# A change to a kernel

A Trainium2 kernel in Tile. Each change is traced through the code before it is run; then its result is given, and at the end why.

## The inputs

From the reference program:

~~~python
D_MODEL = 1024
BATCH = 1
SEQ = 512
DEPTH = 1
HG_HEADS = 8
HG_DK = 128
HG_DV = D_MODEL // HG_HEADS
HG_CHUNK = 32
NSA_HEADS = 8
NSA_GROUPS = 2
NSA_REP = NSA_HEADS // NSA_GROUPS
NSA_DK = 128
NSA_DV = 128
CMP_BLOCK = 32
CMP_STRIDE = 16
CMP_HIDDEN = 128
SLC_BLOCK = 64
SLC_TOPK = 16
WINDOW = 512
Q_BLOCK = 64
FORCE_SCORE = 1e4
REL_BUCKETS = 32
REL_MAX_DIST = 128
N_GROUPS = 4
EXP_PER_GROUP = 8
N_EXPERTS = N_GROUPS * EXP_PER_GROUP
TOPK_IN_GROUP = 2
D_EXPERT = D_MODEL // 2
MOE_BLOCK = 128
ALPHA = (2 * DEPTH) ** 0.25
BETA = (8 * DEPTH) ** -0.25
SPLITS = (HG_HEADS * HG_DK, HG_HEADS * HG_DK, HG_HEADS * HG_DV, HG_HEADS * HG_DV,
          NSA_HEADS * NSA_DK,
          NSA_GROUPS * NSA_DK, NSA_GROUPS * NSA_DV,
          NSA_GROUPS * NSA_DK, NSA_GROUPS * NSA_DV,
          NSA_GROUPS * NSA_DK, NSA_GROUPS * NSA_DV,
          3 * NSA_HEADS, D_MODEL, D_MODEL)
D_IN = sum(SPLITS)
CHUNK = 64
N_MIXERS = 4
N_HEADS = 16
HEAD_DIM = D_MODEL // N_HEADS
def setup_inputs(seed=0):
    out = dict(first_inputs(seed))
    for name, value in second_inputs(seed + 1).items():
        if name != "x":
            out[name + "_2"] = value
    return out
def setup_inputs(seed=0):
    import zlib
    import numpy as np
    out = dict(_drawn_inputs(seed))
    spreads = {}
    factors = {'b_in': 5.6,
     'hg_lb_logits': 4.167,
     'hg_norm_w': 4.765,
     'cmp_pos_k': 8.0,
     'cmp_w1_k': 3.786,
     'cmp_b1_k': 64.0,
     'cmp_w2_k': 4.246,
     'cmp_pos_v': 6.76,
     'cmp_b1_v': 34.875,
     'rel_bias': 3.037,
     'router_grp_b': 22.815,
     'router_exp_b': 16.789}
    for name, (base, spread) in spreads.items():
        noise = np.random.default_rng([zlib.crc32(name.encode()), seed]).standard_normal(out[name].shape)
        drawn = base * np.exp(spread * noise) if base else spread * noise
        out[name] = __import__('jax').numpy.asarray(drawn.astype(out[name].dtype))
    for name, factor in factors.items():
        out[name] = (out[name] * factor).astype(out[name].dtype)
    return out
~~~

## The kernel

This version passes the check below. Parts that the changes do not touch are left out, as marked.

~~~python
import math
from contextlib import ExitStack, contextmanager
import numpy as np
import concourse.bass as bass
import concourse.tile as tile
from concourse import mybir
from concourse.masks import make_identity
F32 = mybir.dt.float32
F32R = mybir.dt.float32r
BF = mybir.dt.bfloat16
I32 = mybir.dt.int32
U8 = mybir.dt.uint8
# ... lines 13 to 18 left out
def AP(t, off, ap):
    return bass.AP(tensor=t.tensor, offset=t.offset + off, ap=ap)
# ... lines 21 to 25 left out
    def tile(self, shape, dtype, **kw):
        size = 4 * math.prod(shape[1:])
        n = self.least or (64 if size >= 512 else None)
        return self.pool.tile(shape, dtype, align_bytes=n, **kw)
# ... lines 30 to 33 left out
def consts(g, pool, wpool):
    nc = g.nc
    g.ident = pool.tile([128, 128], F32, name="ident")
# ... lines 37 to 46 left out
        self.tiles, self.h = tiles, h
# ... lines 48 to 54 left out
    def load(self, a, b, src, queue=None):
# ... lines 56 to 72 left out
    def get(self, a, b, src, queue=None):
        return self.split(self.load(a, b, src, queue), a, b)
def mm3(nc, ps, terms):
    n = len(terms)
    for i, (lh, ll, rh, rl) in enumerate(terms):
        nc.tensor.matmul(ps, lh, rh, start=(i == 0), stop=False)
        nc.tensor.matmul(ps, lh, rl, start=False, stop=False)
        last = nc.tensor.matmul(ps, ll, rh, start=False, stop=(i == n - 1))
# ... lines 81 to 84 left out
        for ps, t in zip(pss, terms):
# ... lines 86 to 89 left out
def split(g, hi, lo, src, tmp=None):
    g.nc.scalar.activation(hi, src, AF.Copy)
    g.nc.vector.tensor_tensor(lo, src, hi.bitcast(F32), op=ALU.subtract)
# ... lines 93 to 96 left out
    nc.scalar.activation(junk, x, AF.Square, accum_out=ss)
# ... lines 98 to 105 left out
        ps = [pp.tile([128, 4, 128], F32, name="tps", tag=t, bufs=b) for t, b in ptags[:8 - k0]]
# ... lines 107 to 117 left out
NOV = 16
SWAP, EARLY = 8, 4
def layer_norm_stats(g, pool, x, tag):
    nc = g.nc
    st = pool.tile([128, 2, 6], F32, name=tag + "st", tag=tag + "st", bufs=2)
# ... lines 123 to 149 left out
def route_state(g, pool):
    nc = g.nc
    r = g.route = G()
    r.row = pool.tile([128, 2, 4], F32, name="row")
# ... lines 154 to 157 left out
    r.at = pool.tile([128, 32], I32, name="at")
    r.obase = pool.tile([128, 1], F32, name="obase")
    r.pidx = iota(g, pool, [128, 1], [[0, 1]], "pidx", 1)
class Front:
    def __init__(self, g, pool, work, pp, ptags, x1d, cols, mods, w_rg, w_re, b_rg, b_re):
        nc = g.nc
        self.g, self.pool, self.work, self.pp, self.ptags, self.x1d = g, pool, work, pp, ptags, x1d
# ... lines 165 to 201 left out
        g, pool, pp = self.g, self.work, self.pp
# ... lines 203 to 212 left out
    def stats(self, i, x, total):
# ... lines 214 to 217 left out
        nc.scalar.activation(junk, x, AF.Square, bias=mv[:, 0:1], accum_out=mv[:, 1:2])
# ... lines 219 to 221 left out
    def high(self, i, x, n):
# ... lines 223 to 225 left out
        nc.scalar.activation(g.nhi[:, i], n, AF.Copy)
# ... lines 227 to 233 left out
def router(g, f, pp, ptag, pbufs):
# ... lines 235 to 238 left out
    def first_max(src, n, name):
        m = rp.tile([128, 4], F32, name=name + "m")
        nc.vector.tensor_reduce(m, src, axis=AX.X, op=ALU.max)
        d = rp.tile([128, 4, n], F32, name=name + "d")
        nc.vector.tensor_tensor(d, src, m[:, :, None].to_broadcast([128, 4, n]), op=ALU.subtract)
# ... lines 244 to 262 left out
    for j, oh in enumerate((oh1, oh2)):
# ... lines 264 to 292 left out
    nc.vector.tensor_reduce(r.row, OH, axis=AX.X, op=ALU.add)
    def rest(pool):
        x, ok, dx = (rp.tile([128, 1], F32, name=n) for n in ("swx", "swo", "swd"))
        le, at = gt[:, :, 0], gt[:, :, 1]
# ... lines 297 to 304 left out
        nc.vector.tensor_scalar(at, r.iot[:, 0:32], x, None, op0=ALU.is_equal)
        nc.vector.scalar_tensor_tensor(at, r.iot[:, 0:32], float(SWAP), at, op0=ALU.is_equal, op1=ALU.subtract)
        nc.vector.tensor_scalar(dx, dx, -1.0, None, op0=ALU.mult)
        nc.vector.scalar_tensor_tensor(at, at, dx, r.iot[:, 0:32], op0=ALU.mult, op1=ALU.add)
        nc.vector.tensor_copy(r.at, at)
# ... lines 310 to 314 left out
        for q, first in enumerate((x64, 64.0 * SWAP)):
            nc.vector.tensor_scalar(ro, r.row, first, None, op0=ALU.subtract)
# ... lines 317 to 319 left out
        nc.vector.scalar_tensor_tensor(r.row, ro, dx, r.row, op0=ALU.mult, op1=ALU.add)
        nc.vector.tensor_scalar(x64, ok, -64.0, 64.0, op0=ALU.mult, op1=ALU.add)
        nc.vector.tensor_scalar(ro, r.row, 2047.5, None, op0=ALU.is_gt)
        nc.vector.scalar_tensor_tensor(r.row, ro, x64, r.row, op0=ALU.mult, op1=ALU.add)
        nc.vector.tensor_copy(r.rowi, r.row)
# ... lines 325 to 347 left out
class Stream:
    def __init__(self, g, w1, w3, w2):
        self.g, self.w, self.raws, self.ring, self.n, self.regs = g, (w1, w3, w2), {}, [], 0, {}
    def add(self, kind, n):
        self.ring += [(kind, n)] * n
    def place(self, own=False):
        while True:
            kind, n = self.ring[self.n % len(self.ring)]
            self.n += 1
            if not (own and isinstance(kind, str)):
                return kind, n
    def alloc(self):
        pool, n = self.place(True)
        return pool.tile([128, 2048], F32, tag="xraw", name="xraw", bufs=n)
    def at(self, e):
        if e not in self.regs:
            r = self.g.route
            self.regs[e] = self.g.nc.values_load(r.at[0:1, e:e + 1], engines=[mybir.EngineType.SP], min_val=0, max_val=31,
                                                 skip_runtime_bounds_check_because="a permutation of 0 .. 31")
        return self.regs[e]
    def fetch(self, e, j, h):
        if (e, j, h) in self.raws:
            return
        w = self.w[j][e:e + 1] if e < EARLY else self.w[j][bass.ds(self.at(e), 1)]
        v = w.rearrange("e (p h k) n -> (e h) p (k n)", p=128, h=2)[h]
        sync, ws = self.g.nc.sync, self.g.ws
        kind, n = self.place()
        if kind == "parts":
            t = [ws.pool.tile([128, 1024], F32, tag=x, name=x + "raw", bufs=ws.nhi) for x in ("whi", "wlo")]
            for q in range(2):
                self.last = sync.dma_start(t[q], v[:, 1024 * q:1024 * q + 1024])
        else:
            u = (ws.raw(1, 2048)[:, 0] if kind == "raw" else
                 kind.tile([128, 2048], F32, tag="xraw", name="xraw", bufs=n))
            self.last = sync.dma_start(u, v)
            t = [u[:, 0:1024], u[:, 1024:2048]]
        self.raws[e, j, h] = t
UP = ((0, 0), (1, 0), (0, 1), (1, 1))
def t2_early(g, pool, w1, w3, w2):
    st = g.stream = Stream(g, w1, w3, w2)
    st.add(pool, 5)
    st.add("raw", g.ws.nraw)
    st.order = [x for e in range(4) for x in [(e, j, h) for j, h in UP] + [(e - 1, 2, h) for h in range(2) if e]]
    while st.n < len(st.ring):
        st.fetch(*st.order.pop(0))
def t2_ahead(g):
    st = g.stream
    for n in LATE:
        st.add(g.es2.enter_context(sbuf(g.tc, name="t2late%d" % n, bufs=1, side="right", reuse_waits="tile")), n)
    st.add("parts", g.ws.nhi)
    st.lraw = st.alloc()
    while st.n < len(st.ring):
        st.fetch(*st.order.pop(0))
def t2(g, yscr, x1d, g2, ln2g_, ln2b_, ahead):
    nc, tc, ws, r, st = g.nc, g.tc, g.ws, g.route, g.stream
    alloc, raws = st.alloc, st.raws
    es = g.es2
    with es:
        pp = es.enter_context(tc.tile_pool(name="t2p", bufs=1, space=PSUM))
        ee = es.enter_context(ExitStack())
        eg = ee.enter_context(sbuf(tc, name="t2g", bufs=1, side="right"))
        def gather(nblk, base, between=None):
            n = nblk * 64
            rb = eg.tile([128, 2, 4], F32, name="rb", tag="rb", bufs=2)
            if isinstance(base, int):
                nc.vector.tensor_scalar(rb, r.row, float(-base), None, op0=ALU.add)
            else:
                nc.vector.tensor_scalar(rb, r.row, base, None, op0=ALU.subtract)
            oh = eg.tile([128, 4, n], F32R, name="oh", tag="oh%d" % nblk, bufs=1)
            for i in range(4):
                o1 = eg.tile([128, 256], F32, name="o1", tag="o1", bufs=1)[:, :n]
                nc.vector.tensor_scalar(o1, r.iot[:, :n], rb[:, 0, i:i + 1], None, op0=ALU.is_equal)
                last = nc.vector.scalar_tensor_tensor(oh[:, i], r.iot[:, :n], rb[:, 1, i:i + 1], o1,
                                                      op0=ALU.is_equal, op1=ALU.add)
            if between is not None:
                with tc.issue_after(last.ins):
                    between()
            xg = eg.tile([128, 8 * nblk, 64], F32, name="xg", tag="xg%d" % nblk, bufs=2 if nblk > 1 else 1)
            def step(s):
# ... lines 427 to 434 left out
                for k in range(8 // nblk):
                    dst, src = xg[:, 8 * s + k * nblk:8 * s + k * nblk + nblk], ps[:, k * nblk:k * nblk + nblk]
                    sc, sh = (g.cols2[:, q, 8 // nblk * s + k:8 // nblk * s + k + 1] for q in range(2))
                    if k % 2:
                        nc.vector.tensor_scalar(dst, src, sc, sh, op0=ALU.mult, op1=ALU.add)
                    else:
                        nc.scalar.activation(dst, src, AF.Identity, scale=sc, bias=sh)
            return xg.rearrange("p (k b) n -> p k b n", b=nblk), step
        def up(xs, raw, together=True):
            pss = [pp.tile([128, 512], F32, name="A", tag="A", bufs=3) for _ in xs]
# ... lines 445 to 454 left out
            for ps in pss:
                ts.append(ep.tile([128, 4, 128], F32, name="ab", tag="ab", bufs=2))
                nc.scalar.copy(ts[-1], ps.rearrange("q (p f) -> q f p", f=4))
            return ts
        def act(t):
            gt = pp.tile([128, 4, 128], F32, name="gt", tag="gt", bufs=1)
            for f in range(4):
                nc.tensor.transpose(gt[:, f], t[:, f], g.ident)
# ... lines 463 to 466 left out
        def down(sgs, raw, stores):
            yps = [pp.tile([128, 512], F32, name="yp", tag="yp", bufs=2) for _ in sgs]
            for h in range(2):
                w = raw(2, h)
                for yp, sg in zip(yps, sgs):
                    for ff in range(2):
                        f = 2 * h + ff
                        for nh in range(2):
                            nc.tensor.matmul(yp[64 * nh:64 * nh + 64], sg[:, f], w[ff][:, 512 * nh:512 * nh + 512],
                                             start=(f == 0), stop=(f == 3))
            for yp, store in zip(yps, stores):
# ... lines 478 to 481 left out
                else:
                    for nh in range(2):
                        p = slice(64 * nh, 64 * nh + 64)
                        nc.vector.tensor_tensor(store[:, 512 * nh:512 * nh + 512], yp[p], g2t[p], op=ALU.mult)
        def indirect_weights(ebcol, t):
# ... lines 487 to 490 left out
            ix = ep.tile([128, 2], I32, name="ix", tag="ix", bufs=2)
            nc.vector.tensor_copy(ix, ixf)
            def one(j, h):
                wv = st.w[j].rearrange("e (p h k) n -> (e p h) (k n)", p=128, h=2)
                nc.gpsimd.indirect_dma_start(out=t, out_offset=None, in_=wv,
                                             in_offset=bass.IndirectOffsetOnAxis(ap=ix[:, h:h + 1], axis=0))
# ... lines 497 to 508 stand in the diff
                return raws.pop((e, j, h))
            return get
        def feed(e):
            q, b = e // 4, e % 4
            if e == SWAP - 2:
                xgs[None], step = gather(1, 2048)
                step(0)
            if q == 7:
                return
            if b == 0:
                xgs[q + 1], xgs["step"] = gather(4, (e + 4) * 64)
# ... lines 520 to 528 stand in the diff
                for j, t in enumerate((o1, oh[:, i])):
                    nc.vector.tensor_scalar(t, r.iot[:, 0:128], rb[:, j, i:i + 1], r.c[:, j, i:i + 1],
                                            op0=ALU.is_equal, op1=ALU.mult)
                nc.vector.tensor_tensor(oh[:, i], o1, oh[:, i], op=ALU.add)
            ps = pp.tile([128, 4, 128], F32, name="ohp", tag="gps", bufs=2)
            for i in range(4):
                nc.tensor.transpose(ps[:, i], oh[:, i], g.ident)
# ... lines 536 to 548 stand in the diff
            for i in range(4):
                if i % 2 == 0:
# ... lines 551 to 566 stand in the diff
                nc.vector.tensor_scalar(r.obase, r.obase, 64.0, None, op0=ALU.add)
                ebn = ep.tile([128, NOV], F32, name="ebn", tag="ebn")
                nc.vector.tensor_copy(ebn[:, 0:NOV - 1], r.eb[:, 1:NOV])
                nc.vector.tensor_copy(r.eb[:, 0:NOV - 1], ebn[:, 0:NOV - 1])
                one = indirect_weights(r.eb[:, 0:1], st.lraw)
                xg, step = gather(1, r.obase)
                step(0)
                def store_dyn(y):
# ... lines 575 to 580 left out
                    nc.gpsimd.indirect_dma_start(out=yscr.rearrange("r (h n) -> (r h) n", h=2),
# ... lines 582 to 584 left out
        xgs[0], step = gather(4, 0, lambda: (g.low(), g.rest(eg)))
# ... lines 586 to 589 left out
        g2t = ep.tile([128, 512], F32, name="g2t")
        for nh in range(2):
            nc.gpsimd.dma_start(g2t[64 * nh:64 * nh + 64], AP(g2, 512 * nh, [[0, 64], [1, 512]]))
        def behind(e, ts):
            feed(e)
            return [act(t) for t in ts]
        general()
# ... lines 597 to 617 stand in the diff
        x2 = Parts([g.x_tile(F32) for _ in range(4)], 1)
        with sbuf(tc, name="t2f", bufs=1) as fp:
            g.dg2 = []
# ... lines 621 to 634 stand in the diff
            with tc.issue_after(last.ins):
                ahead()
    return x2
HQ, HF, HI, HGT, NQ = 0, 1024, 2048, 3072, 4096
KC, VC, KS, VS, KW, VW, NG, MGH, MGN = 5120, 5376, 5632, 5888, 6144, 6400, 6656, 6680, 7704
def per_partition(g, cp, lp, pp, lists, name):
    nc = g.nc
# ... lines 642 to 645 left out
    for eng, src, off, cnt, names in lists:
        eng.dma_start(t[r:r + cnt], AP(src, off, [[128, cnt], [1, 128]]))
# ... lines 648 to 650 left out
    ps = pp.tile([128, 512], F32, name="ptp", tag="pj", bufs=3)
    nc.tensor.transpose(ps[:, :rows], t[:rows], g.ident[:rows, :rows])
    nc.scalar.activation(pt, ps[:, :rows], AF.Copy)
    return out
class Ada:
    def __init__(self, g, pool, pp, ptag="pj", pbufs=3):
        self.g, self.pool, self.pp, self.ptag, self.pbufs = g, pool, pp, ptag, pbufs
# ... lines 658 to 682 left out
    def col(self, w, s, v, h, b, dst, gain=None, **kw):
        nc = self.g.nc
        a = yield from self.acc(w, s, v, h, **kw)
        ps = self.pp.tile([128, 512], F32, name="adp", tag=self.ptag, bufs=self.pbufs)
        for j in range(4):
            nc.tensor.matmul(ps[:, j:j + 1], a[:, j * 128:(j + 1) * 128], self.g.ones[:, 0:1], start=True, stop=True)
        nc.vector.tensor_tensor(dst, ps[:, 0:4], b, op=ALU.add)
        if gain is not None:
            nc.vector.scalar_tensor_tensor(dst, dst, 1.0, gain, op0=ALU.add, op1=ALU.mult)
        yield
    def first(self, pool, s, parts):
        nc = self.g.nc
        ps = self.pp.tile([128, 512], F32, name="adp", tag="ho", bufs=1)
        for v, (raws, b, dst, add) in enumerate(parts):
# ... lines 697 to 706 left out
        def last():
            for v, (raws, b, dst, add) in enumerate(parts):
                self.last = nc.vector.scalar_tensor_tensor(dst, ps[:, 4 * v:4 * v + 4], add, b, op0=ALU.add, op1=ALU.add)
        return last
    def row(self, w, s, v, h, b, dst, add, mul=None):
        nc = self.g.nc
        br = self.pool.tile([1, 512], F32, name="br", tag="br", bufs=1)
        nc.gpsimd.dma_start(br, AP(b, v * 1024 + h * 512, [[512, 1], [1, 512]]))
        if mul is not None:
# ... lines 716 to 718 left out
        ps = self.pp.tile([128, 512], F32, name="adr", tag=self.ptag, bufs=self.pbufs)
        nc.tensor.matmul(ps[0:1], self.g.ones[:, 0:1], a, start=True, stop=True)
        nc.vector.scalar_tensor_tensor(br, ps[0:1], add, br, op0=ALU.add, op1=ALU.add)
        if mul is not None:
            nc.vector.tensor_tensor(br, br, mr, op=ALU.mult)
        nc.gpsimd.dma_start(dst[0:1, h * 512:h * 512 + 512], br)
# ... lines 725 to 732 left out
def ada_first(ada, d, m, ca):
    q = []
    for n, v, add in (("g1", 2, 1.0), ("sc2", 4, 1.0), ("sh2", 3, 0.0), ("g2", 5, 1.0)):
        q += [ada.row(d.ada_w[0], ca, v, h, d.ada_b[0], getattr(m, n), add) for h in range(2)]
    return q
def ada_second(ada, d, m, vec, ca2, names):
    q = []
    for n in names:
        for h in range(2):
            c = slice(4 * h, 4 * h + 4)
            if n in ("gm", "gf"):
                v, k = {"gm": (2, 1), "gf": (5, 3)}[n]
                q.append(ada.row(d.ada_w_2[0], ca2, v, h, d.ada_b_2[0], getattr(m, n), 0.0, d.norm_g_2[0, k:k + 1]))
            else:
                v, b, gain = {"Am": (1, "scm", "ng0"), "Bm": (0, "shm", None), "Af": (4, "scf", "ng2"),
                              "Bf": (3, "shf", None)}[n]
                q.append(ada.col(d.ada_w_2[0], ca2, v, h, vec[b][:, c], getattr(m, n)[:, c],
                                 gain=vec[gain][:, c] if gain else None))
    return q
def t1(g, d):
    nc, tc = g.nc, g.tc
    top = ExitStack()
    with top:
        pp = top.enter_context(tc.tile_pool(name="t1p", bufs=1, space=PSUM))
# ... lines 757 to 768 left out
        for i in range(4):
            x = xp.tile([128, 1024], F32, name="x%d" % i)
            nc.sync.dma_start(x, d.x[0, 128 * i:128 * i + 128])
            xs.append(x)
# ... lines 773 to 782 left out
        for h in range(2):
            for v in (0, 1):
                for k in range(2):
                    r = (ws.raw(4, 512) if len(raws) < 3 else
                         xp.tile([128, 4, 512], F32, name="xraw", tag="xraw", bufs=5))
                    nc.sync.dma_start(r, w_ada[:, 4 * k:4 * k + 4, v * 1024 + h * 512:v * 1024 + h * 512 + 512])
                    raws.append(r)
# ... lines 790 to 807 left out
        for k in (4, 5, 6, 7, 0, 1, 2, 3):
            tag, n = ("pj", 3) if k > 3 else (("b0", "hU")[k // 2], 2)
            ps = pp.tile([128, 4, 128], F32, name="tps", tag=tag, bufs=n)
            for i in range(4):
                nc.tensor.transpose(ps[:, i], xs[i][:, k * 128:(k + 1) * 128], g.ident)
            hf[k] = ps.rearrange("p a b -> p (a b)")
            if k > 3:
                t = op_.tile([128, 512], F32, name="xnT", tag="o", bufs=8)
                nc.scalar.activation(t, hf[k], AF.Copy)
                hf[k] = t
        def sums(h):
            c = slice(4 * h, 4 * h + 4)
            return ada.first(xp, ca, [(raws[4 * h + 2 * v:4 * h + 2 * v + 2], vec[n][:, c], dst[:, c], float(v))
                                      for v, (n, dst) in enumerate((("sh1", H1), ("sc1", S1)))])
        last = [sums(0), sums(1)]
        first = ws.split(first, 8, 256)
        with tc.issue_after(ws.last.ins):
            last[0]()
        scaled(0)
        last[1]()
# ... lines 828 to 834 left out
        nc.gpsimd.dma_start(oh, d.onehot)
# ... lines 836 to 840 left out
        for h2 in range(2):
            ps = pp.tile([128, 512], F32, name="vbp", tag="b0", bufs=2)
            nc.tensor.matmul(ps[0:8], rel, oh[:, 512 * h2:512 * h2 + 512], start=True, stop=True)
            nc.scalar.activation(vb[:, 512 * h2:512 * h2 + 512], ps[0:8], AF.Copy)
# ... lines 845 to 849 left out
        with tc.issue_after(ada.last.ins):
# ... lines 851 to 864 left out
        def feat(whi, wlo, f):
            pump()
            ps = pp.tile([128, 512], F32, tag="pj", name="pj", bufs=3)
            s = slice(f * 128, f * 128 + 128)
            mm3(nc, ps, [(whi[:, k, s], wlo[:, k, s], hhi[:, k], hlo[:, k]) for k in range(8)])
            return ps
        def tok(whi, wlo, i, n, ps):
            if i % 2:
                pump()
            s = slice(i * 128, i * 128 + 128)
# ... lines 875 to 889 left out
        nc.gpsimd.dma_start(bv[:, 0, 0:256], AP(b_in, VS, [[0, 128], [1, 256]]))
        nc.gpsimd.dma_start(bv[:, 1], AP(b_in, VW, [[0, 128], [1, 280]]))
# ... lines 892 to 906 left out
        with sbuf(tc, 32, name="t1g", bufs=1) as gp:
# ... lines 908 to 914 left out
            st = gp.tile([128, 512], F32, name="st")
            nc.gpsimd.memset(st, 0.0)
# ... lines 917 to 924 left out
            for pr in range(4):
                bhi = gp.tile([128, 256], F32, name="bhi", tag="bhi", bufs=1)
                nc.gpsimd.dma_start(bhi, AP(b_in, HI + 256 * pr, [[0, 128], [1, 256]]))
# ... lines 928 to 930 left out
                else:
                    pss = [pp.tile([128, 512], F32, tag="pj", name="pj", bufs=3) for _ in range(2)]
                    mm3_by_k(nc, pss, [[(first[0][:, k, s], first[1][:, k, s], hhi[:, k], hlo[:, k]) for k in range(8)]
                                       for s in (slice(0, 128), slice(128, 256))])
                for f in range(2):
# ... lines 936 to 944 left out
                    nc.vector.tensor_copy(st[:, 0::32], ft[:, 0:512:32])
                    nc.vector.memset(ft[:, 0:512:32], 0.0)
                    F = gp.tile([128, 512], F32, name="F", tag="F", bufs=2)
                    nc.vector.tensor_tensor_scan(F, ft[:, 0:512], st, 0.0, op0=ALU.mult, op1=ALU.add)
# ... lines 949 to 953 left out
                    nc.vector.tensor_tensor(AP(K, 128, [p0, [640, 4], [160, 4], [1, 32]]), kv,
# ... lines 955 to 961 left out
                    nc.vector.tensor_tensor(AP(K, 0, [p0, [640, 4], [160, 4], [1, 32]]), kv,
# ... lines 963 to 969 left out
                    fs.append((F, K, P, P4))
                qw = ws.get(8, 256, w_in[:, :, HQ + 256 * pr:HQ + 256 * pr + 256])
                qs = []
                for f in range(2):
# ... lines 974 to 980 left out
                    qs.append((qin, qx))
# ... lines 982 to 991 left out
                for f in range(2):
# ... lines 993 to 995 left out
                    gs.append(sg)
                side_proj(pr)
                for f in range(2):
# ... lines 999 to 1001 left out
                    kt = pp.tile([128, 3, 128], F32, name="kt", tag="b0", bufs=2)
                    for tt in range(3):
                        nc.tensor.transpose(kt[:, tt], K[:, tt, 4], g.ident)
                    ku = gp.tile([128, 3, 128], F32, name="ku", tag="ku", bufs=2)
                    nc.scalar.activation(ku, kt, AF.Copy)
                    A = pp.tile([128, 4, 128], F32, name="hA", tag="b0", bufs=2)
                    am = attm[h % 2]
                    for c in range(4):
                        n = 32 * c + 32
                        for tt in range(4):
                            q0 = 128 * tt + 32 * c
                            nc.tensor.matmul(A[0:n, tt, 32 * c:n], K[:, tt, c, 0:n], qin[:, q0:q0 + 32],
                                             start=True, stop=True)
                        nc.vector.copy_predicated(am[0:n, :, 32 * c:n],
                                                  mask[0:n, None, 32 * c:n].to_broadcast([n, 4, 32]), A[0:n, :, 32 * c:n])
# ... lines 1017 to 1024 left out
                    for tt in range(3):
                        S2 = gp.tile([128, 128], F32, name="S", tag="S", bufs=3)
                        if S is None:
# ... lines 1028 to 1034 left out
                    on = gp.tile([128, 4, 128], F32, name="on", tag="on", bufs=1)
                    for tt in range(4):
                        nc.scalar.activation(on[:, tt], o[:, tt], AF.Square, accum_out=ss[:, tt:tt + 1])
                    nc.scalar.activation(ss, ss, AF.Sqrt, bias=g.eps6, scale=1.0 / 128)
                    nc.vector.reciprocal(ss, ss)
                    oT = pp.tile([128, 4, 128], F32, name="oT", tag="b0", bufs=2)
                    for tt in range(4):
                        nc.scalar.activation(on[:, tt], o[:, tt], AF.Copy, scale=ss[:, tt:tt + 1])
                        nc.tensor.transpose(oT[:, tt], on[:, tt], g.ident)
# ... lines 1044 to 1046 left out
                    outs[0].append(ob)
        with sbuf(tc, name="t1c", bufs=1) as cpo:
# ... lines 1049 to 1051 left out
            for nm, col, w1, w2, pos, b1 in cmps:
# ... lines 1053 to 1060 left out
                st_.append((kt, w2t, pr_))
            w1ts = []
            for nm, col, w1, w2, pos, b1 in cmps:
# ... lines 1064 to 1067 left out
                w1ts.append(w1t)
            wg = ws.load(8, 24, w_in[:, :, NG:NG + 24])
            wgs = cpo.tile([128, 8, 48], F32R, name="wgs")
            nc.scalar.activation(wgs[:, :, 0:24], wg, AF.Copy)
            nc.vector.tensor_tensor(wgs[:, :, 24:48], wg, wgs[:, :, 0:24].bitcast(F32), op=ALU.subtract)
            II = cpo.tile([48, 24], F32, name="II48")
            nc.vector.tensor_tensor(II, g.ident[0:48, 0:24], g.ident[0:48, 24:48], op=ALU.add)
# ... lines 1075 to 1080 left out
            nc.scalar.activation(gsb, gps[0:48], AF.Copy)
# ... lines 1082 to 1087 left out
            for br, (nm, col, w1, w2, pos, b1) in enumerate(cmps):
                kt, w2t, pr_ = st_[br]
                ps = pp.tile([128, 512], F32, name="posp", tag="b0", bufs=2)
                nc.tensor.transpose(ps[:, 0:32], pr_, g.ident[0:32, 0:32])
# ... lines 1092 to 1094 left out
                for f in range(2):
                    src = AP(kt, 512 * f, [list(kt.ap[0]), [1, 32], [16, 31]])
                    nc.vector.tensor_tensor(bl[:, :, f], src, post[:, :, None].to_broadcast([128, 32, 31]),
# ... lines 1098 to 1104 left out
                ps = pp.tile([128, 512], F32, name="c2p", tag="b0", bufs=2)
# ... lines 1106 to 1114 left out
        with sbuf(tc, name="t1q", bufs=1) as qp:
            zt = qp.tile([128, 512], F32, name="zt")
            nc.gpsimd.memset(zt, 0.0)
            def zeros(r0, n):
                nc.gpsimd.dma_start(g.yscr[r0:r0 + n].rearrange("p (a n) -> p a n", n=512),
                                    zt[0:n, None].to_broadcast([n, 2, 512]))
            ev = [0]
            def evac(dst, src):
                ev[0] += 1
                if ev[0] % 2:
                    nc.vector.tensor_copy(dst, src)
                else:
                    nc.scalar.activation(dst, src, AF.Copy)
            for pr in range(4):
                qw = ws.get(8, 256, w_in[:, :, NQ + 256 * pr:NQ + 256 * pr + 256])
                qT = qp.tile([128, 2, 512], F32, name="qT", tag="qT", bufs=2)
                for f in range(2):
                    nc.vector.tensor_scalar(qT[:, f], feat(*qw, f), vec["nq"][:, 2 * pr + f:2 * pr + f + 1],
                                            -(128.0 ** -0.5), op0=ALU.add, op1=ALU.mult)
                for f in range(2):
                    h = 2 * pr + f
# ... lines 1136 to 1143 stand in the diff
                    sp_ = pp.tile([128, 4, 31], F32, name="scp", tag="b0", bufs=2)
                    for i in range(4):
                        nc.tensor.matmul(sp_[:, i], qT[:, f, 128 * i:128 * i + 128], kcmp[:, gg],
                                         start=True, stop=True)
                    sc = qp.tile([128, 4, 31], F32, name="sc", tag="sc", bufs=2)
                    nc.vector.tensor_tensor(sc, sp_, AP(W, 481, [list(W.ap[0]), [128, 4], [-16, 31]]), op=ALU.add)
                    sm = qp.tile([128, 2, 4], F32, name="sm", tag="sm", bufs=2)
# ... lines 1151 to 1157 left out
                    ctp = pp.tile([128, 512], F32, name="ctp", tag="b0", bufs=2)
                    for i in range(4):
                        nc.tensor.transpose(ctp[0:31, 128 * i:128 * i + 128], sc[:, i], g.ident)
# ... lines 1161 to 1164 left out
                    last = ("kw", 3)
                    for br, (kn, vn) in enumerate((("ks", "vs"), ("kw", "vw"))):
                        for i in range(4):
# ... lines 1168 to 1175 left out
                            nc.scalar.activation(P[:, :n], P[:, :n], AF.Exp, scale=-1.0, bias=mn[:, 0:1],
                                                 accum_out=mn[:, 1:2])
# ... lines 1178 to 1181 left out
                            tp = pp.tile([128, 4, 128], F32, name="tp", tag="b0", bufs=2)
                            for j in range(i + 1):
                                nc.tensor.transpose(tp[:, j], P[:, 128 * j:128 * j + 128], g.ident)
                            PT = qp.tile([128, 4, 128], F32, name="PT", tag="PT", bufs=2)
                            evac(PT[:, 0:i + 1], tp[:, 0:i + 1])
                            for j in range(i + 1):
                                nc.tensor.matmul(o[:, 128 * i:128 * i + 128], vv[vn][:, j, 128 * gg:128 * gg + 128],
                                                 PT[:, j], start=False, stop=((kn, i) == last and j == i))
                    ob = np_.tile([128, 512], F32, name="n", tag="n", bufs=8)
                    nc.scalar.activation(ob, o, AF.Copy)
                    outs[1].append(ob)
# ... lines 1193 to 1201 left out
        with sbuf(tc, name="t1mm", bufs=1) as tp_:
# ... lines 1203 to 1206 left out
            for q, (p, tag) in enumerate(((op_, "o"), (np_, "n"))):
                for k in range(8):
# ... lines 1209 to 1214 left out
                    lo2[q].append(lo)
            for c in range(4):
                ts = []
                for q, (col, nm, wb) in enumerate(((MGH, "mgh", wbh), (MGN, "mgn", wbn))):
                    w = ws.get(8, 256, w_in[:, :, col + 256 * c:col + 256 * c + 256])
                    sgs = []
                    for f in range(2):
# ... lines 1222 to 1224 left out
                        sgs.append(sg)
                    wh, wl = ws.get(8, 256, wb[:, :, 256 * c:256 * c + 256])
                    for f in range(2):
                        ps = pp.tile([128, 512], F32, tag="pj", name="pj", bufs=3)
                        s = slice(f * 128, f * 128 + 128)
# ... lines 1230 to 1232 left out
                    ts.append(sgs)
# ... lines 1234 to 1239 left out
def finish_t1(g, d, pp, mhi, mlo, em):
# ... lines 1241 to 1243 left out
    def x_tile(dtype):
        first = dtype == F32R and not g.xt[dtype]
        pool, kw = (early, {}) if first else (g.xpool, {"tag": "xt", "bufs": 4})
        g.xt[dtype].append(pool.tile([128, 1, 1024], dtype, name="xt", **kw))
# ... lines 1248 to 1260 left out
    def bcast(src, name):
        t = xp.tile([128, 1024], F32, name=name)
        nc.sync.dma_start(t, AP(src, 0, [[0, 128], [1, 1024]]))
        return t
    G1, l1g, l1b = bcast(m.g1, "G1"), bcast(d.ln1_g[0], "l1g"), bcast(d.ln1_b[0], "l1b")
    raw.append(ws.load(8, 256, wo[:, :, 768:1024]))
    g.cols2 = early.tile([128, 2, 8], F32, name="cols")
    f = Front(g, xk, xp, pp, ("ho", 1, "b0", 2), g.x1d, g.cols2, (m.sc2, m.sh2),
# ... lines 1269 to 1272 left out
    tot = xp.tile([128, 4, 5], F32, name="tot")
    tot2 = xp.tile([128, 4], F32, name="tot2")
    xss = []
    def product(i, c):
        s, cs, xi = slice(128 * i, 128 * i + 128), slice(256 * c, 256 * c + 256), x1[:, i]
        ps = pp.tile([128, 256], F32, tag="pj", name="pj", bufs=3)
        hi, lo = w[c]
        last = mm3(nc, ps, [(mhi[:, k, s], mlo[:, k, s], hi[:, k], lo[:, k]) for k in range(8)])
# ... lines 1281 to 1284 left out
        t = tot[:, i]
        q = c + (c == 3)
        nc.vector.scalar_tensor_tensor(xi[:, cs], xi[:, cs], 2.0 ** 0.25, y, op0=ALU.mult, op1=ALU.add,
                                       accum_out=t[:, q:q + 1])
        if c == 2:
            nc.vector.tensor_scalar(t[:, 3:4], t[:, 0:1], t[:, 1:2], t[:, 2:3], op0=ALU.add, op1=ALU.add)
        if c == 3:
            xs = xp.tile([128, 1024], F32, name="ax", tag="ax", bufs=2)
            layer_norm(g, xp, xi, t[:, 3:5], l1g, l1b, xs, "l1", tot2[:, i:i + 1])
            xss.append(xs)
        return last
    for c in range(2):
# ... lines 1297 to 1300 left out
        w.append(ws.split(raw[2 + c], 8, 256))
# ... lines 1302 to 1312 left out
    for i, c in ((0, 2), (1, 2), (0, 3), (1, 3), (2, 2), (2, 3), (3, 2), (3, 3)):
        mm = product(i, c)
        if (i, c) == (1, 2):
            with tc.issue_after(mm.ins):
# ... lines 1317 to 1319 left out
    for q in (2, 3):
        with tc.issue_after(f.last_sqrt.ins):
# ... lines 1322 to 1340 left out
def t3(g, x2, raws, w_qkv, w_o, w_in, w_out, out):
    nc, tc, ws, mod = g.nc, g.tc, g.ws, g.mod
    es = ExitStack()
    with es:
        pp = es.enter_context(tc.tile_pool(name="t3p", bufs=1, space=PSUM))
# ... lines 1346 to 1359 left out
        with es2:
# ... lines 1361 to 1366 left out
            nc.vector.tensor_copy(identb, g.ident)
# ... lines 1368 to 1370 left out
            with tc.issue_after(g.last_sqrt.ins):
                pre = nc.scalar.preload_act_table_set("natural_log_exp_and_others")
            ks = [ap.tile([128, 4, 512], F32R, name="k%d" % j) for j in range(2)]
            for k in ks:
                for b in range(2):
                    other = slice(64 - 64 * b, 128 - 64 * b)
# ... lines 1377 to 1381 left out
            def proj_qk(n):
                whi, wlo = weights(n)
                pss = [pp.tile([128, 512], F32, tag="pj", name="pj", bufs=3) for _ in range(2)]
                terms = [[(whi[:, k, s], wlo[:, k, s], hhi[:, k], hlo[:, k]) for k in range(8)]
                         for s in (slice(0, 128), slice(128, 256))]
# ... lines 1387 to 1393 left out
                for b in range(2):
                    own, other = (slice(64 * x, 64 * x + 64) for x in (b, 1 - b))
                    nc.scalar.activation(q[own, b], pss[0][own], AF.Copy, scale=0.125)
                    nc.vector.scalar_tensor_tensor(q[other, b], pss[0][own], 0.125, q[own, b].bitcast(F32),
                                                   op0=ALU.mult, op1=ALU.subtract)
                for b in range(2):
                    own, other = (slice(64 * x, 64 * x + 64) for x in (b, 1 - b))
                    nc.scalar.activation(k[own, b], pss[1][own], AF.Copy)
                    if b:
                        nc.vector.tensor_copy(k[other, b], pss[1][own])
                    else:
                        nc.scalar.activation(k[other, b], pss[1][own], AF.Copy)
                    nc.vector.tensor_tensor(k[own, 2 + b], pss[1][own], k[own, b].bitcast(F32), op=ALU.subtract)
                return q, k
            def proj_v(n):
                whi, wlo = weights(n)
                v = ap.tile([128, 4, 256], F32, name="v", bufs=2)
                for i2 in range(2):
                    ps = pp.tile([128, 2, 256], F32, tag="pj", name="pj", bufs=3)
                    for j in range(2):
                        s = slice((2 * i2 + j) * 128, (2 * i2 + j) * 128 + 128)
                        mm3(nc, ps[:, j], [(hhi[:, k, s], hlo[:, k, s], whi[:, k], wlo[:, k]) for k in range(8)])
                    nc.scalar.activation(v[:, 2 * i2:2 * i2 + 2], ps, AF.Copy)
                return v
            ev = [0]
            def attn(grp, f, q, k, v):
                at = [ap.tile([128, 10, 128], F32, name="aT", tag="aT", bufs=4) for _ in range(2)]
                for i, hs in ((0, (0, 1)), (1, (0, 1)), (2, (0,)), (3, (0,)), (3, (1,)), (2, (1,))):
# ... lines 1422 to 1426 left out
                    s = slice(128 * i, 128 * i + 128)
                    for b, r in enumerate(hs):
# ... lines 1429 to 1439 left out
                    for b in range(nb):
                        c = slice(b * n, b * n + n)
                        nc.vector.tensor_tensor_scan(rest[:, c][:, ::-1], one0[:, 512 - n:][:, ::-1], e[:, c][:, ::-1],
                                                     0.0, op0=ALU.mult, op1=ALU.add)
                    r3 = rest.rearrange("p (b n) -> p b n", b=nb)
                    nc.vector.tensor_tensor(r3, z, r3, op=ALU.subtract)
                    a = e
                    nc.scalar.activation(a, rest, AF.Exp)
                    for b, r in enumerate(hs):
                        tp = pp.tile([128, 4, 128], F32, tag="tr", name="tr", bufs=1)
# ... lines 1450 to 1468 stand in the diff
                v = proj_v(3 * grp + 1)
                attn(grp, 0, q, k, v)
                attn(grp, 1, *proj_qk(3 * grp + 2), v)
        eh.close()
        if True:
            def out_stage(bp, wfetch, terms, nk, gv, rsname, dst_fn):
                G_ = bp.tile([128, 1024], F32, name="G", tag="G")
                nc.gpsimd.dma_start(G_, AP(gv, 0, [[0, 128], [1, 1024]]))
                y = bp.tile([128, 4, 1024], F32, name="y", tag="y")
                ss = bp.tile([128, 4, 2], F32, name="yss", tag="yss")
                for nh in range(2):
                    c = slice(nh * 512, nh * 512 + 512)
# ... lines 1481 to 1486 left out
                    k, late = 0, []
                    while k < nk:
                        kn = min(4, nk - k if nk - k < 8 else nk - k - 8 or 4)
                        whi, wlo = wfetch(k, kn, nh)
                        for kk in range(kn):
                            if k >= nk - 8 and nh:
                                late.append((k + kk, whi[:, kk], wlo[:, kk]))
# ... lines 1494 to 1497 left out
                    for i in range(4):
                        for t in late:
                            mm(t[0], i, *t[1:])
                        junk = bp.tile([128, 512], F32, name="yjunk", tag="yjunk", bufs=2)
                        nc.scalar.activation(junk, ps[i], AF.Square, accum_out=ss[:, i, nh:nh + 1])
                        nc.vector.tensor_tensor(y[:, i, c], ps[i], G_[:, c], op=ALU.mult)
                        if nh:
# ... lines 1505 to 1517 left out
            out_stage(bp, lambda k, kn, nh: ws.get(kn, 512, wo_v[:, k:k + kn, nh * 512:nh * 512 + 512]),
                      lambda k, i: (ohi[:, k, 128 * i:128 * i + 128], olo[:, k, 128 * i:128 * i + 128]),
                      8, mod.gm, "rs1", lambda i: dg.append(rms_diag(g, cp, x2[:, i], i)))
# ... lines 1521 to 1527 left out
            for c in range(11):
                gh, gl = ws.get(8, 256, wi_v[:, :, c * 256:c * 256 + 256])
                uh, ul = ws.get(8, 256, wi_v[:, :, 2816 + c * 256:2816 + c * 256 + 256])
                for f in range(2):
                    s = slice(f * 128, f * 128 + 128)
# ... lines 1533 to 1548 left out
            out_stage(bp, lambda k, kn, nh: ws.get(kn, 512, wf_v[:, k:k + kn, nh * 512:nh * 512 + 512]),
# ... lines 1550 to 1557 left out
def bucket_onehot():
# ... lines 1559 to 1563 left out
    oh = np.zeros((33, 1024), np.float32)
    oh[np.where(dist < 0, 32, b), np.arange(1024)] = 1
    return oh
def program(tc, d, out):
# ... lines 1568 to 1570 left out
    with sbuf(tc, 32, name="c", bufs=1) as cp, sbuf(tc, 256, name="w", bufs=1, side="right", reuse_waits="tile") as wp, \
            tc.tile_pool(name="dd", bufs=1, space=DRAM) as dp, ExitStack() as g.xo_:
# ... lines 1573 to 1576 left out
        g.yscr = dp.tile([(32 + NOV) * 64, 1024], F32, name="yscr")
# ... lines 1578 to 1580 left out
        for j, n in enumerate(("g1", "sc2", "sh2", "g2", "gm", "gf")):
# ... lines 1582 to 1586 left out
        x2 = t2(g, g.yscr, g.x1d, m.g2, d.ln2_g[0], d.ln2_b[0],
                lambda: raws.extend(t3_ahead(g, d.sb_w_qkv_2[0])))
        t3(g, x2, raws, d.sb_w_qkv_2[0], d.sb_w_o_2[0], d.ffn_w_in_2[0], d.ffn_w_out_2[0], out[0])
def kernel(**inputs):
# ... lines 1591 to 1595 left out
    host["onehot"] = bucket_onehot()
# ... lines 1597 to 1604 left out
~~~

## The check

Each version is built for the chip and then run in the instruction-level simulator with its race detector on. The run must end, and the outputs must be finite and agree with the reference within bounds. A version can fail by a data race, a semaphore race, a deadlock, NaN or inf, wrong values, a read of memory that it has not written, or a refusal by the build. The simulator fills memory that was never written with NaN and refuses most reads of bytes that still belong to an earlier tile. Tile gives a tile its slot at its first write; tiles of one tag take their slots in the order in which the code first writes them, while other ready work may be reordered; a deadlock over slots is found when the kernel is built.

## Change 1, to the kernel above

~~~diff
--- before.py
+++ after.py
@@ -497,12 +497,10 @@
                 return t[:, 0:1024], t[:, 1024:2048]
             return one
         def store_at(row):
-            if row == 29 * 64:
-                return y29.append
-            if 1920 <= row < 2048:
-                return ylast[row - 1920:row - 1856]
+            if 1792 <= row < 2048:
+                return lasts[row // 128 - 14][1][row % 128:row % 128 + 64]
             return lambda y: nc.gpsimd.dma_start(yscr[row:row + 64].rearrange("r (h n) -> h r n", h=2), y)
-        xgs, y29 = {}, []
+        xgs, lasts = {}, []
         def raw(e):
             def get(j, h):
                 st.fetch(e, j, h)
@@ -520,9 +518,9 @@
             xgs["step"](b)
         def sources(e):
             return [(xgs[e // 4], e % 4)] + ([(xgs[None], 0)] if e == SWAP else [])
-        def onehot_last():
+        def onehot(q):
             rb = eg.tile([128, 2, 4], F32, name="rb", tag="rb", bufs=2)
-            nc.vector.tensor_scalar(rb, r.row, -30.0 * 64, None, op0=ALU.add)
+            nc.vector.tensor_scalar(rb, r.row, -128.0 * q, None, op0=ALU.add)
             oh = eg.tile([128, 4, 128], F32, name="ohl", tag="oh4", bufs=1)
             for i in range(4):
                 o1 = eg.tile([128, 256], F32, name="o1", tag="o1", bufs=1)[:, 0:128]
@@ -536,13 +534,9 @@
             t = alloc()
             oht = t[:, 0:512].rearrange("p (i n) -> p i n", i=4)
             nc.scalar.copy(oht, ps)
-            return oht, t[:, 512:1536]
+            lasts.append((oht, t[:, 512:1536]))
         def late():
             xa, yy, last = [], [], []
-            DG = alloc()[:, 0:1024].rearrange("p (i n) -> p i n", n=128)
-            for i in range(4):
-                for j in range(2):
-                    nc.vector.tensor_scalar(DG[:, 2 * i + j], g.ident, r.c[:, j, i:i + 1], None, op0=ALU.mult)
             def go(f, **kw):
                 with tc.issue_after(last[-1].ins) if last else ExitStack():
                     last.append(f(**kw))
@@ -551,16 +545,27 @@
                     t = alloc().rearrange("p (i n) -> p i n", i=2)
                     xa += [t[:, 0], t[:, 1]]
                 go(nc.gpsimd.dma_start, out=xa[i], in_=x1d[128 * i:128 * i + 128])
+            for i in range(4):
                 t = alloc().rearrange("p (j n) -> p j n", j=2)
                 for j in range(2):
                     go(nc.gpsimd.indirect_dma_start, out=t[:, j], out_offset=None, in_=yscr,
                        in_offset=bass.IndirectOffsetOnAxis(ap=r.rowi[:, j, i:i + 1], axis=0))
                 yy.append(t)
-                if i == 1:
-                    lnt = alloc()
-                    for q, v in enumerate((ln2g_, ln2b_)):
-                        go(nc.gpsimd.dma_start, out=lnt[:, 1024 * q:1024 * q + 1024], in_=AP(v, 0, [[0, 128], [1, 1024]]))
-            return lnt[:, 0:1024], lnt[:, 1024:2048], xa, yy, last[-1], DG
+            lnt = alloc()
+            for q, v in enumerate((ln2g_, ln2b_)):
+                go(nc.gpsimd.dma_start, out=lnt[:, 1024 * q:1024 * q + 1024], in_=AP(v, 0, [[0, 128], [1, 1024]]))
+            st.ring, st.n = [p for p in st.ring if isinstance(p[0], str)], 0
+            return lnt[:, 0:1024], lnt[:, 1024:2048], xa, yy, last[-1]
+        def combine(q, i, tot=None):
+            oht, y = lasts[q]
+            for nh in range(2):
+                s = slice(512 * nh, 512 * nh + 512)
+                ps = pp.tile([128, 512], F32, name="cps", tag="A", bufs=3)
+                nc.tensor.matmul(ps, oht[:, i], y[:, s], start=True, stop=True)
+                last = nc.vector.scalar_tensor_tensor(xa[i][:, s], xa[i][:, s], 1.0 if q else 2.0 ** 0.25, ps,
+                                                      op0=ALU.mult, op1=ALU.add,
+                                                      **({} if tot is None else {"accum_out": tot[:, nh:nh + 1]}))
+            return last
         def general():
             nrun = nc.values_load(r.nov[0:1, 0:1], min_val=0, max_val=NOV - 1)
             with tc.For_i(0, nrun, 1):
@@ -597,21 +602,21 @@
         s_ = behind(0, up(sources(0), raw(0)))
         for e in range(32):
             ts = up(sources(e + 1), raw(e + 1)) if e < 31 else None
-            if e == 30:
-                for h in range(2):
-                    st.fetch(e, 2, h)
-                with tc.issue_after(st.last.ins):
-                    late_store = nc.sync.dma_start(yscr[1856:1920].rearrange("r (h n) -> h r n", h=2), y29[0])
-                with tc.issue_after(late_store.ins):
-                    for h in range(2):
-                        st.fetch(31, 2, h)
             down(s_, raw(e), [store_at(64 * e), store_at(2048)][:len(s_)])
             if ts:
                 s_ = behind(e + 1, ts)
+            if e == 27:
+                for q in (14, 15):
+                    onehot(q)
+                ln2g, ln2b, xa, yys, last = late()
             if e == 29:
-                oht, ylast = onehot_last()
+                for i in range(4):
+                    combine(0, i)
             if e == 30:
-                ln2g, ln2b, xa, yys, last, DG = late()
+                for i in range(4):
+                    for j in range(2):
+                        nc.vector.scalar_tensor_tensor(xa[i], yys[i][:, j], r.c[:, j, i:i + 1], xa[i],
+                                                       op0=ALU.mult, op1=ALU.add)
         with tc.issue_after(g.pins[0][0].ins):
             nc.scalar.preload_act_table_set("sqrt_and_others")
         ee.close()
@@ -621,14 +626,7 @@
             for i in range(4):
                 a = xa[i]
                 tot = fp.tile([128, 2], F32, name="tot", tag="tot", bufs=4)
-                for nh in range(2):
-                    s = slice(512 * nh, 512 * nh + 512)
-                    ps = pp.tile([128, 512], F32, name="cps", tag="A", bufs=3)
-                    nc.tensor.matmul(ps, oht[:, i], ylast[:, s], start=True, stop=False)
-                    for j in range(2):
-                        nc.tensor.matmul(ps, DG[:, 2 * i + j], yys[i][:, j, s], start=False, stop=(j == 1))
-                    nc.vector.scalar_tensor_tensor(a[:, s], a[:, s], 2.0 ** 0.25, ps, op0=ALU.mult, op1=ALU.add,
-                                                   accum_out=tot[:, nh:nh + 1])
+                combine(1, i, tot)
                 layer_norm(g, fp, a, tot, ln2g, ln2b, x2[:, i], "l2")
                 g.dg2.append(rms_diag(g, fp, x2[:, i], i, g.xpool, ("ljunk2", 1)))
                 g.pins.append((g.last_sqrt, g.last_dg))
@@ -1136,8 +1134,8 @@
                     gg = h // 4
                     W = qp.tile([128, 897], F32, name="W", tag="W", bufs=2)
                     with tc.issue_after(nc.gpsimd.dma_start(W, AP(g.vbias, 1024 * h, [[1, 128], [1, 897]])).ins):
-                        if h == 1:
-                            zeros(1920, 128)
+                        if h < 2:
+                            zeros(1792 + 128 * h, 128)
                         if h > 1:
                             for q in range(2):
                                 zeros(1792 + 160 * h + 80 * q, 80)
@@ -1450,19 +1448,19 @@
                         for j in range(i + 1):
                             nc.tensor.transpose(tp[:, j], a[:, b * n + j * 128:b * n + j * 128 + 128], g.ident)
                         ev[0] += 1
-                        b0 = i * (i + 1) // 2
-                        dst = at[r][:, b0:b0 + i + 1]
-                        if ev[0] % 2:
-                            nc.vector.tensor_copy(dst, tp[:, 0:i + 1])
-                        else:
-                            nc.scalar.activation(dst, tp[:, 0:i + 1], AF.Copy)
+                        for dst, src in [(at[r][:, i:i + 3 * min(i, 2) + 1:3], tp[:, 0:min(i, 2) + 1])] + (
+                                [(at[r][:, 7], tp[:, 3])] if i == 3 else []):
+                            if ev[0] % 2:
+                                nc.vector.tensor_copy(dst, src)
+                            else:
+                                nc.scalar.activation(dst, src, AF.Copy)
                 op = pp.tile([128, 512], F32, tag="pv", name="pv", bufs=1)
-                for i in range(4):
-                    for j in range(i + 1):
-                        for r in range(2):
-                            c = 128 * f + 64 * r
-                            nc.tensor.matmul(op[64 * r:64 * r + 64, 128 * i:128 * i + 128], v[:, j, c:c + 64],
-                                             at[r][:, i * (i + 1) // 2 + j], start=(j == 0), stop=(j == i))
+                for j in range(4):
+                    for r in range(2):
+                        c = 128 * f + 64 * r
+                        blocks = at[r][:, 4 * j:3 * j + 4] if j < 3 else at[r][:, 7:8]
+                        nc.tensor.matmul(op[64 * r:64 * r + 64, 128 * j:], v[:, j, c:c + 64],
+                                         blocks.rearrange("p a b -> p (a b)"), start=(j == 0), stop=(j == 3))
                 split(g, ohi[:, 2 * grp + f], olo[:, 2 * grp + f], op)
             for grp in range(4):
                 q, k = proj_qk(3 * grp)
~~~

### Trace

1. Hunks in diff order.
 - `store_at`: rows 1792..2047 go to SBUF views in `lasts`; `y29` is removed.
 - `onehot(q)`: base 128q; appends `(oht, y)` to `lasts`. Uses tags `rb`, `oh4`, `o1`, PSUM `gps`, and one `xraw` slot.
 - `late()`: no `DG`; xa loads, then gathers, then `lnt`; `st.ring` is cut to its string entries and `st.n` set to 0.
 - `combine(q, i, tot)`: PSUM tag `A`, updates `xa[i]`.
 - Main loop: sync `late_store` and early fetches removed; work added at e = 27, 29, 30.
 - Final loop: `combine(1, i, tot)` replaces three matmuls per half.
 - `t1`: also zeros rows 1792..1919.
 - `attn`: `at` block order changes; PV matmuls become j-major and wider.

2. `store_at` by number. Row 28*64 = 1792 gives `lasts[0]`, partitions 0:64. Row 1856 gives `lasts[0]`, 64:128. Row 1920 gives `lasts[1]`, 0:64. Row 1984 gives `lasts[1]`, 64:128. Row 2048 takes the lambda. `lasts` is filled at the end of iteration 27, and `store_at(64 * 28)` is first evaluated in iteration 28, so the list index exists. The `else` branch writes both 512-column halves of each view, so all 128 partitions by 1024 columns of each `y` are written by its two experts.

3. Does `onehot` collide with the gather's `oh` (tag `oh4`, bufs=1)? The last `gather(4, ...)` comes in `feed(24)`; its steps 0..3 run in `feed(24)`..`feed(27)`, and `feed(27)` is called from `behind(27)` in iteration 26. `feed(28)` hits `if q == 7: return`. The two `ohl` tiles therefore follow the last reader, and the second waits on the first one's transposes, which need only `gps` slots and the ACT copy. No cycle.

4. Slots of `xraw`. The nine tiles now are two one-hot, two xa, four yy and one `lnt`. Before, they were one one-hot, `DG`, two xa, four yy and one `lnt`: also nine, all written before the final loop that reads all of them. The passing build therefore has at least nine own slots. `place(True)` takes them consecutively round the ring, so no pool is asked for more than its share before a wrap. Earlier weight tiles in those slots are read by an `up` or a `down` that already stands earlier in the code, so they release without needing the new tiles. LATE itself is not printed, but the comparison does not need it.

5. After the cut, the ring holds only `("raw", nraw)` and `("parts", nhi)`. The remaining fetches are up 29..31 and down 28..31. Each is popped by `raws.pop` right where it is used, at most two halves of `down` or four tiles of `up`. Could `st.alloc` spin for ever in `place(True)` with no own entry? Both `onehot` calls and every `alloc()` in `late` precede the cut, and no printed call follows it. Restarting at `raw` only alters which tag comes next; all older tiles in those tags have readers earlier in the code. The unprinted body of `ws.raw` is not judged.

6. The gathers now run at e = 27. They read `yscr` after the stores of experts 0..27, of row block 2048 at e = SWAP, and of `general()`, all traced earlier; `yscr` is a Tile DRAM tile, so these become dependencies with semaphore waits. The Trainium skill says DMAs on one queue are not ordered and that the completion semaphore is the ordering, which is what Tile emits for such a dependency. No later expert writes `yscr`: 28..31 go to SBUF. Removing `late_store` takes no wait that another reader needed.

7. Are all gathered rows written? Rows 0..1791 come from experts. `zeros(1792, 128)` at h=0 and `zeros(1920, 128)` at h=1 cover 1792..2047. Block 2048..2111 comes from the swap store. For h=2..7, 1792+160h runs from 2112 to 3072 = (32+16)*64. The range is complete. Tokens of slots 28..31 gather zeros there and receive their values by one-hot instead, so nothing is counted twice.

8. Order of updates to `xa`.
 - e=29: `combine(0, i)` follows `down(29)`; xa becomes xa*2^0.25 + ps.
 - e=30: both `yys[i][:, j] * r.c` terms are added, the weights that `DG` carried.
 - End: `combine(1, i, tot)` scales by 1.0, adds, and `accum_out` sums the final value for each half.
 
 The total equals the former expression, and `tot` is over the finished row. `lasts[1]` gets expert 31 before the loop ends.

9. Operands. `oht[:, i]` is [128 rows, 128 tokens], `y[:, s]` is [128, 512] F32, and `ps` is one bank. The DVE op has one PSUM tensor. In the e=30 op both tensors and the pointer start at partition 0, so the quadrant hazard does not arise. `A` has 3 slots, each freed by its own DVE read; `up(31)` follows in the next iteration. The closure names `xa`, `lasts` and `pp` are bound before the first call at e=29. `last` is still a gpsimd DMA for `issue_after(last.ins)`, as `combine` uses a local name.

10. `attn` layout. Writes are at i+3j for j ≤ min(i,2): i=0 → 0; i=1 → 1,4; i=2 → 2,5,8; i=3 → 3,6,9 plus 7. All ten blocks are distinct. Slice `3:10:3` has three entries, matching `tp[:, 0:3]`. Reads: j=0 takes 0..3, j=1 takes 4..6 (i=1,2,3), j=2 takes 8,9 (i=2,3), j=3 takes 7 (i=3). Output columns `128*j:` have widths 512, 384, 256, 128. All match.

11. PSUM accumulation of `op`. For r=0, the j=0 start clears and writes all 512 columns of quadrants 0 and 1; for r=1, quadrants 2 and 3. The Trainium skill's PSUM page makes the zero region bank × written quadrants, so neither start clears the other's bits. Every later matmul lands on set bits and adds. Before, each i issued its own start in the same bank after finished groups; now there is only one start per half. Columns 0..383 never get `stop`: the skill says `last_mm` has no observable effect, and `t1` likewise puts its only `stop` on the final 128-column block of `o` and then reads all of it.

12. The evacuation for i=3 is now two instructions on one engine from `tp` (bufs=1). Both are readers of that tile, so its release depends on both. They write disjoint blocks of `at`.

13. Weighing: no printed line leads to a failure. The riskiest new access is the gather of `yscr` at e = 27 while experts 28..31 are outstanding; `if 1792 <= row < 2048`, which diverts those experts, together with `zeros(1792 + 128 * h, 128)` closes it. Slot pressure from nine early `xraw` tiles comes second, closed by the equal count and the ring cut. The forecast is a pass.

Verdict before the run: it passes the check (chance of passing: 86 in 100).

### Result

The version passed the check. It also gave the right result on a Trainium2 chip.

## Why change 1 passed

A near version deadlocked:

~~~text
DeadlockException: Deadlock detected!
Tile xraw_9683 (needed by I-9684, InstDMACopy from kernel.py::382) is waiting for a slot of tag 'xraw' (without tag= or offset=, a tile's tag is its name) of pool 't2raw' (bufs=5); all of that tag's slots are held by xraw_9579, xraw_9605, xraw_9607, xraw_9610, xraw_9613.
If the tiles on a line above must be live at the same time, raise bufs= for their tag or give some of them another tag.
  line 1598, in kernel: with tile.TileContext(nc) as tc:
~~~

From that version to this one:

~~~diff
--- before.py
+++ after.py
@@ -555,4 +555,5 @@
             for q, v in enumerate((ln2g_, ln2b_)):
                 go(nc.gpsimd.dma_start, out=lnt[:, 1024 * q:1024 * q + 1024], in_=AP(v, 0, [[0, 128], [1, 1024]]))
+            st.ring, st.n = [p for p in st.ring if isinstance(p[0], str)], 0
             return lnt[:, 0:1024], lnt[:, 1024:2048], xa, yy, last[-1]
         def combine(q, i, tot=None):
~~~

The fragile place is slot pressure on `xraw`. `late()` moved from e == 30 to e == 27, and `alloc` gives its tiles the pool-owned `xraw` slots. The second one-hot tile, both xa tiles and `lnt` are read until the final loop, which comes after expert 31's `down`; the first one-hot tile is read until e == 29 and the `yy` tiles until e == 30. `up` for experts 29..31 and `down` for 28..31 still fetch weights after the call.

The near version lacks only `st.ring, st.n = [p for p in st.ring if isinstance(p[0], str)], 0`. Its `place()` could still return a pool, so `fetch` reached `kind.tile([128, 2048], F32, tag="xraw", ...)`. The message shows a DMA's tile waiting for an `xraw` slot of `t2raw` (bufs=5), with five tiles holding all slots. Line 382 is `self.last = sync.dma_start(u, v)` in `fetch`, so the waiter is a weight load. The gaps between the holders' numbers fit the two one-hot tiles, both xa tiles and the first `yy` tile. The first of these to be freed is read by `combine(0, i)` at e == 29, after expert 29's `down`, and the others are freed later still, so a load needed before that point never gets a slot.

With the cut, later fetches use only `"raw"` and `"parts"`. In the kernel before, every weight fetch preceded `late()`, because `st.fetch(31, 2, h)` stood at the top of e == 30.

The rule comes from the message: a new tile of a tag needs a free slot.

The trace in hindsight. Step 5 comes nearest: it lists the weight fetches left after the cut and the tags they use. But it tests whether `place(True)` could spin, and says the restart "only alters which tag comes next"; it does not say that without the cut those fetches would enter `xraw`.

Loose, step 13: slot pressure "closed by the equal count and the ring cut" does not say that the count fails without the cut. The near version has the same nine tiles (2+2+4+1) and deadlocked; the equal count alone does not close it. Step 4's comparison leaves out that weight fetches now follow `late()`.

The other counts hold on recount: zeros to row 3072, `at` blocks 0..9, widths 512 to 128. The passing run settles the doubts on the e = 27 gathers and the single `start` per half. The body of `ws.raw` was unprinted, as step 5 says.

To carry over. When long-lived tiles taken from a shared slot ring are allocated earlier, list every later allocation from that ring that must finish before they are freed, and find the line that steers it elsewhere; an unchanged tile count does not show it.
